# A change to a kernel

A Trainium2 kernel in Tile for eight cores. Each change is traced through the code before it is run; then its result is given, and at the end why.

## The inputs

From the reference program:

~~~python
D_MODEL = 1024
BATCH = 1
SEQ = 1024
DEPTH = 1
CONV_CH = D_MODEL
CONV_WIDTH = 31
N_HEADS = 16
HEAD_DIM = 64
ATTN_DIM = N_HEADS * HEAD_DIM
DILATION_GROUPS = ((128, 1), (512, 4), (2048, 16))
ATTN_BLOCK = 128
D_FF = 2816
FFN_CONV_WIDTH = 3
EPS = 1e-6
SPLITS = (2 * CONV_CH, 2 * CONV_CH + ATTN_DIM, 2 * CONV_CH + 2 * ATTN_DIM, 2 * CONV_CH + 3 * ATTN_DIM)
IN_COLS = 2 * CONV_CH + 3 * ATTN_DIM + 2 * D_MODEL
kernel_name = "hybrid_conformer_conv_dilated_attn_block"
_drawn_inputs = setup_float32
def setup_float32(seed: int = 0) -> dict:
    key = jax.random.key(0)
    ks = jax.random.split(key, 18)
    f32 = jnp.float32
    def nrm(k, shape, scale):
        return jax.random.normal(k, shape, f32) * scale
    return {
        'x': nrm(ks[0], (BATCH, SEQ, D_MODEL), 1.0),
        'norm1_g': 1.0 + nrm(ks[1], (DEPTH, D_MODEL), 0.1),
        'w_in': nrm(ks[2], (DEPTH, D_MODEL, IN_COLS), D_MODEL ** -0.5),
        'gate_b': nrm(ks[3], (DEPTH, 2 * D_MODEL), 0.02),
        'conv_w': nrm(ks[4], (DEPTH, CONV_WIDTH, CONV_CH), CONV_WIDTH ** -0.5),
        'conv_b': nrm(ks[5], (DEPTH, CONV_CH), 0.02),
        'conv_norm_g': 1.0 + nrm(ks[6], (DEPTH, CONV_CH), 0.1),
        'w_conv_out': nrm(ks[7], (DEPTH, CONV_CH, D_MODEL), CONV_CH ** -0.5),
        'q_norm_g': 1.0 + nrm(ks[8], (DEPTH, HEAD_DIM), 0.1),
        'k_norm_g': 1.0 + nrm(ks[9], (DEPTH, HEAD_DIM), 0.1),
        'w_attn_out': nrm(ks[10], (DEPTH, ATTN_DIM, D_MODEL), ATTN_DIM ** -0.5),
        'w_out': nrm(ks[11], (DEPTH, D_MODEL, D_MODEL), D_MODEL ** -0.5),
        'norm2_g': 1.0 + nrm(ks[12], (DEPTH, D_MODEL), 0.1),
        'w_up': nrm(ks[13], (DEPTH, D_MODEL, 2 * D_FF), D_MODEL ** -0.5),
        'ffn_conv_w': nrm(ks[14], (DEPTH, FFN_CONV_WIDTH, 2 * D_FF), FFN_CONV_WIDTH ** -0.5),
        'ffn_conv_b': nrm(ks[15], (DEPTH, 2 * D_FF), 0.02),
        'w_down': nrm(ks[16], (DEPTH, D_FF, D_MODEL), D_FF ** -0.5),
    }
def setup_float32(seed=0):
    import zlib
    import numpy as np
    out = dict(_drawn_inputs(seed))
    spreads = {}
    factors = {'gate_b': 8.0, 'conv_b': 4.126, 'q_norm_g': 4.121, 'k_norm_g': 3.58, 'ffn_conv_b': 4.043}
    for name, (base, spread) in spreads.items():
        noise = np.random.default_rng([zlib.crc32(name.encode()), seed]).standard_normal(out[name].shape)
        drawn = base * np.exp(spread * noise) if base else spread * noise
        out[name] = __import__('jax').numpy.asarray(drawn.astype(out[name].dtype))
    for name, factor in factors.items():
        out[name] = (out[name] * factor).astype(out[name].dtype)
    return out
def setup_inputs():
    return {k: jnp.asarray(v).astype(jnp.bfloat16) for k, v in setup_float32(0).items()}
~~~

## The kernel

This version passes the check below. Lines that stand in the diff are not repeated here, as marked.

~~~python
import numpy as np
from concourse import mybir, bass, masks
from concourse.libnrt import (TRN2_NUM_CORES_PER_NODE, PhysicalAddress, get_dma_mask_from_physical, logical_to_physical_core_id)
BF = mybir.dt.bfloat16
F32 = mybir.dt.float32
ACT = mybir.ActivationFunctionType
ALU = mybir.AluOpType
G = [list(range(8))]
NODE = TRN2_NUM_CORES_PER_NODE
ALL = ("core_a", "core_b", "hbm")
def input_shard_spec():
    return {"conv_w": (None, None, ALL), "conv_b": (None, ALL)}
def chip_plan(node):
    phys_of = [logical_to_physical_core_id(lg, node, trn_type="TRN2") for lg in range(NODE)]
    progs = {}
    for lg, ps in enumerate(phys_of):
        first = lg - lg % 8
        progs[ps] = (lg % 8, tuple((pd, get_dma_mask_from_physical(ps, pd)) for pd in phys_of[first:first + 8]))
    return progs
def attn_table():
    r = np.arange(128)[:, None]
    c = np.arange(1024)[None, :]
    dist = r + 896 - c
    cnt = ((dist >= 0) & (dist <= 128)).astype(np.float64)
    cnt += (dist >= 0) & (dist <= 512) & (dist % 4 == 0)
    cnt += (dist >= 0) & (dist % 16 == 0)
    h = np.arange(16)
    slope = 2.0 ** (-8.0 * (h + 1) / 16)
    t = np.log(np.maximum(cnt, 1))[None] - slope[:, None, None] * dist[None]
    return np.where(cnt[None] > 0, t, -1e30).astype(np.float32)
def kernel(tc, ins, outs):
    nc = tc.nc
    out = outs[0]
    x = ins["x"][0]
    w_in = ins["w_in"][0]
    tbl = nc.inline_tensor(attn_table(), name="attn_tbl")
# ... lines 37 to 51 stand in the diff
        nc.vector.memset(ones[:], 1.0 / 1024)
        bones = cst.tile([128, 128], BF, name="bones")
        nc.vector.memset(bones[:], 0.0)
        nc.vector.memset(bones[0:64, 0:64], 1.0 / 64)
# ... lines 56 to 96 stand in the diff
        nc.gpsimd.dma_start(out=vs[28:29, 64:128], in_=ins["k_norm_g"][:, :])
        nc.gpsimd.dma_start(out=vs[8:16, :], in_=ins["norm2_g"][0].rearrange("(k p) -> k p", p=128))
        nc.gpsimd.dma_start(out=vs[16:24, :], in_=ins["conv_norm_g"][0].rearrange("(k p) -> k p", p=128))
# ... lines 100 to 111 stand in the diff
        nc.gpsimd.dma_start(out=fw[:, 0, :], in_=ins["ffn_conv_w"][0, 0:2].rearrange("t (k p) -> (t k) p", p=128))
        nc.gpsimd.dma_start(out=fw[0:44, 1, :], in_=ins["ffn_conv_w"][0, 2:3].rearrange("t (k p) -> (t k) p", p=128))
        nc.gpsimd.dma_start(out=fw[44:88, 1, :], in_=ins["ffn_conv_b"][0].rearrange("(k p) -> k p", p=128))
        def ldw2(name):
            ws = []
            src = ins[name][0].rearrange("(k p) c -> p k c", p=128)
            for hf in range(2):
                w = wslot([128, 4, 1024])
# ... lines 120 to 127 stand in the diff
        def ld_up(c):
            w = wslot([128, 8, 2, 256])
            src = ins["w_up"][0].rearrange("(k p) (v c) -> p k v c", p=128, v=2)
            for v in range(2):
                nc.sync.dma_start(out=w[:, :, v, :], in_=src[:, :, v, 256 * c:256 * c + 256])
            wu.append(w)
        def ld_dn(c):
            n = min(4, 22 - 4 * c)
            w = wslot([128, 4, 1024])
            nc.sync.dma_start(out=w[:, 0:n], in_=ins["w_down"][0].rearrange("(k p) c -> p k c", p=128)[:, 4 * c:4 * c + n, :])
            wd.append(w)
        for c in range(11):
            ld_up(c)
# ... lines 141 to 348 stand in the diff
                nc.vector.scalar_tensor_tensor(c2[:, v, :], pu[:, v, 0:128], fcol[:, j:j + 1], c0[:, v, :], ALU.mult, ALU.add)
            sg = rp.tile([128, 128], F32, tag="sg", name="sg", bufs=4)
# ... lines 351 to 369 stand in the diff
~~~

## The check

Each version is built for the chip and then run in the instruction-level simulator with its race detector on. The run must end, and the outputs must be finite and agree with the reference within bounds. A version can fail by a data race, a semaphore race, a deadlock, NaN or inf, wrong values, a read of memory that it has not written, or a refusal by the build. The simulator fills memory that was never written with NaN and refuses most reads of bytes that still belong to an earlier tile. Tile gives a tile its slot at its first write; tiles of one tag take their slots in the order in which the code first writes them, while other ready work may be reordered; a deadlock over slots is found when the kernel is built.

## Change 1, to the kernel above

~~~diff
--- before.py
+++ after.py
@@ -37,15 +37,16 @@
     hmk = np.ones((8, 128, 1), np.float32)
     hmk[0] = 0
     hmt = nc.inline_tensor(hmk, name="halo_mask")
-    plans = [chip_plan(0), chip_plan(1)]
-    same = plans[0] == plans[1]
     pid = nc.sync.partition_id()
     pidg = nc.gpsimd.partition_id()
-    with tc.sbuf_pool(name="cst", bufs=1) as cst, tc.psum_pool(name="ps", bufs=1) as psp:
-        def psa(shape, dt=F32):
-            return psp.tile(shape, dt, tag="a", name="psa", bufs=4)
-        def pss(shape, dt=F32):
-            return psp.tile(shape, dt, tag="s", name="pss", bufs=2)
+    EN = mybir.EngineType
+    with tc.sbuf_pool(name="cst", bufs=1) as cst, tc.psum_pool(name="ps", bufs=1) as psp, \
+            tc.manual_schedule(engines={EN.PE, EN.Activation, EN.DVE}):
+        def pst(tag, shape, dt=F32):
+            return psp.tile(shape, dt, tag=tag, name="p" + tag, bufs=2)
+        nc.scalar.preload_act_table_set("natural_log_exp_and_others")
+        vs = cst.tile([128, 128], BF, name="vs")
+        nc.gpsimd.dma_start(out=vs[0:8, :], in_=ins["norm1_g"][0].rearrange("(k p) -> k p", p=128))
         ident = cst.tile([128, 128], BF, name="ident")
         masks.make_identity(nc, ident[:])
         ones = cst.tile([128, 128], BF, name="ones")
@@ -56,41 +57,46 @@
         nc.vector.memset(bones[64:128, 64:128], 1.0 / 64)
         epst = cst.tile([128, 1], F32, name="epst")
         nc.vector.memset(epst[:], 1e-6)
-        vs = cst.tile([128, 128], BF, name="vs")
         fw = cst.tile([88, 2, 128], BF, name="fw")
-        cols = cst.tile([128, 60], F32, name="cols")
+        cw = cst.tile([32, 128], BF, name="cw")
+        nc.gpsimd.memset(cw[:], 0.0)
+        cols = cst.tile([128, 32], F32, name="cols")
         fcol = cst.tile([128, 176], F32, name="fcol")
         hm = cst.tile([128, 1], F32, name="hm")
         xown = cst.tile([128, 1024], BF, name="xown")
         xhal = cst.tile([2, 1024], BF, name="xhal")
         xoT = cst.tile([128, 8, 130], F32, name="xoT")
-        sA = cst.tile([128, 8, 390], BF, name="sA")
-        rA = cst.tile([128, 8, 390], BF, name="rA")
-        sB = cst.tile([128, 8, 130], BF, name="sB")
-        rB = cst.tile([128, 8, 130], BF, name="rB")
+        sC = cst.tile([128, 8, 130], BF, name="sC")
+        rC = cst.tile([128, 8, 130], BF, name="rC")
+        sB = cst.tile([128, 8, 390], BF, name="sB")
+        rB = cst.tile([128, 8, 390], BF, name="rB")
+        sB4 = sB[:].rearrange("p d (a c) -> p d a c", a=3)
+        rB4 = rB[:].rearrange("p d (a c) -> p d a c", a=3)
+        nc.gpsimd.memset(sB4[:, 0, :, 0:2], 0.0)
+        nc.gpsimd.memset(sC[:, 0, 0:2], 0.0)
+        csq = cst.tile([128, 8, 130], BF, name="csq")
+        cg = cst.tile([128, 8, 130], BF, name="cg")
+        cs = cst.tile([128, 8, 130], BF, name="cs")
         wp = tc.sbuf_pool(name="wp", bufs=1)
         wpool = wp.__enter__()
         def wslot(shape):
-            return wpool.tile(shape, BF, tag="w", name="w", bufs=10)
+            return wpool.tile(shape, BF, tag="w", name="w", bufs=9)
         p1 = tc.sbuf_pool(name="p1", bufs=1)
         pp = p1.__enter__()
-        nc.gpsimd.dma_start(out=vs[0:8, :], in_=ins["norm1_g"][0].rearrange("(k p) -> k p", p=128))
-        xt = [pp.tile([128, 1024], BF, tag="x", name="x", bufs=3) for i in range(8)]
+        xt = [pp.tile([128, 1024], BF, tag="x", name="x", bufs=5) for i in range(8)]
         w1 = [pp.tile([128, 8, 128], BF, name=f"w1_{s}") for s in range(7)]
         def ldx(i):
             nc.sync.dma_start(out=xt[i][:], in_=x[128 * i:128 * i + 128, :])
         def ldw(s):
             nc.sync.dma_start(out=w1[s][:], in_=w_in[:, bass.ds(pid * 128 + 1024 * s, 128)].rearrange("(k p) c -> p k c", p=128))
-        for i in range(3):
+        ldx(0)
+        ldw(4)
+        ldx(1)
+        ldw(2)
+        ldx(2)
+        ldw(3)
+        for i in range(3, 8):
             ldx(i)
-        ldw(2)
-        ldx(3)
-        ldw(3)
-        ldw(4)
-        for i in range(4, 8):
-            ldx(i)
-        ldw(0)
-        ldw(1)
         nc.gpsimd.dma_start(out=vs[27:28, 0:64], in_=ins["q_norm_g"][:, :])
         nc.gpsimd.dma_start(out=vs[27:28, 64:128], in_=ins["q_norm_g"][:, :])
         nc.gpsimd.dma_start(out=vs[28:29, 0:64], in_=ins["k_norm_g"][:, :])
@@ -100,12 +106,12 @@
         nc.gpsimd.dma_start(out=vs[24:25, :], in_=ins["gate_b"][:, bass.ds(pidg * 128, 128)])
         nc.gpsimd.dma_start(out=vs[25:26, :], in_=ins["gate_b"][:, bass.ds(pidg * 128 + 1024, 128)])
         nc.gpsimd.dma_start(out=vs[26:27, :], in_=ins["conv_b"][:, :])
-        nc.gpsimd.dma_start(out=vs[29:60, :], in_=ins["conv_w"][0])
+        nc.gpsimd.dma_start(out=cw[0:31, :], in_=ins["conv_w"][0])
         T = [pp.tile([128, 1024], F32, name=f"T{h}") for h in range(2)]
         for h in range(2):
             nc.sync.dma_start(out=T[h][:], in_=tbl[bass.ds(pid * 2 + h, 1)].rearrange("o r c -> (o r) c"))
-        ldw(5)
-        ldw(6)
+        for s in (1, 0, 5, 6):
+            ldw(s)
         nc.sync.dma_start(out=xown[:], in_=x[bass.ds(pid * 128, 128), :])
         nc.sync.dma_start(out=xhal[:], in_=x[bass.ds(((pid + 7) & 7) * 128 + 126, 2), :])
         nc.sync.dma_start(out=hm[:], in_=hmt[bass.ds(pid, 1)].rearrange("o p c -> (o p) c"))
@@ -120,8 +126,8 @@
                 nc.sync.dma_start(out=w[:], in_=src[:, 4 * hf:4 * hf + 4, :])
                 ws.append(w)
             return ws
+        w_co = ldw2("w_conv_out")
         w_ao = ldw2("w_attn_out")
-        w_co = ldw2("w_conv_out")
         w_o = ldw2("w_out")
         wu = []
         wd = []
@@ -141,208 +147,355 @@
             if c % 2 == 1:
                 ld_dn(c // 2)
         ld_dn(5)
-        pv0 = psa([128, 8], BF)
-        nc.tensor.transpose(pv0[:], vs[0:8, :], ident[0:8, 0:8])
-        g1 = cst.tile([128, 8], F32, name="g1")
-        nc.vector.tensor_copy(g1[:], pv0[:])
         hT = [pp.tile([128, 8, 512], BF, name=f"hT{h}") for h in range(2)]
         ss = pp.tile([128, 8], F32, name="ss")
         rst = pp.tile([128, 8], F32, name="rst")
-        for i in range(8):
+        g1 = cst.tile([128, 8], F32, name="g1")
+        def xa(i):
             sc = pp.tile([128, 1024], BF, tag="sc", name="sc", bufs=1)
             nc.scalar.activation(sc[:], xt[i][:], ACT.Square, accum_out=ss[:, i:i + 1])
             nc.scalar.activation(rst[:, i:i + 1], ss[:, i:i + 1], ACT.Ln, bias=epst[:], scale=1.0 / 1024)
             nc.scalar.activation(rst[:, i:i + 1], rst[:, i:i + 1], ACT.Exp, scale=-0.5)
+        def xb(i):
             xs = pp.tile([128, 1024], BF, tag="xs", name="xs", bufs=2)
             nc.vector.tensor_scalar(xs[:], xt[i][:], rst[:, i:i + 1], None, ALU.mult)
-            pt = psa([128, 8, 128], BF)
+            pt = pst("s", [128, 8, 128], BF)
             for k in range(8):
                 nc.tensor.transpose(pt[:, k, :], xs[:, 128 * k:128 * k + 128], ident[:])
             nc.vector.tensor_tensor(hT[i // 4][:, :, 128 * (i % 4):128 * (i % 4) + 128], pt[:],
                                     g1[:].unsqueeze(2).to_broadcast([128, 8, 128]), ALU.mult)
-        pv = psa([128, 60], BF)
-        nc.tensor.transpose(pv[:, 0:60], vs[0:60, :], ident[0:60, 0:60])
-        nc.vector.tensor_copy(cols[:], pv[:])
-        gq = cst.tile([128, 1], F32, name="gq")
-        nc.vector.tensor_scalar(gq[:], cols[:, 27:28], 0.125, None, ALU.mult)
-        gk = cols[:, 28:29]
-        hb = cst.tile([128, 2], F32, name="hb")
-        nc.vector.tensor_scalar(hb[:], cols[:, 24:26], 0.5, None, ALU.mult)
-        def zmm(s, hf):
-            p = psa([128, 512])
+        def zmm(s, hf, p):
             for k in range(8):
                 nc.tensor.matmul(p[:], w1[s][:, k, :], hT[hf][:, k, :], start=(k == 0), stop=(k == 7))
-            return p
-        qk = [[pp.tile([128, 512], BF, name=f"qk{j}{hf}") for hf in range(2)] for j in range(2)]
+        def vmm(i, p):
+            for k in range(8):
+                nc.tensor.matmul(p[:, i % 4, :], hT[i // 4][:, k, 128 * (i % 4):128 * (i % 4) + 128], w1[4][:, k, :], start=(k == 0), stop=(k == 7))
+        def zmm1(s, i, p):
+            c = slice(128 * (i % 4), 128 * (i % 4) + 128)
+            for k in range(8):
+                nc.tensor.matmul(p[:, c], w1[s][:, k, :], hT[i // 4][:, k, c], start=(k == 0), stop=(k == 7))
+        pv0 = pst("t", [128, 8], BF)
+        nc.tensor.transpose(pv0[:], vs[0:8, :], ident[0:8, 0:8])
+        nc.vector.tensor_copy(g1[:], pv0[:])
         V = [pp.tile([128, 4, 2, 65], BF, name=f"V{hf}") for hf in range(2)]
         for hf in range(2):
             nc.gpsimd.memset(V[hf][:, :, :, 64:65], 1.0)
-        for hf in range(2):
+        qk = [[pp.tile([128, 512], BF, name=f"qk{j}{hf}") for hf in range(2)] for j in range(2)]
+        gq = cst.tile([128, 1], F32, name="gq")
+        gk = cols[:, 28:29]
+        hb = cst.tile([128, 2], F32, name="hb")
+        cgs = cst.tile([128, 8], F32, name="cgs")
+        WP = cst.tile([128, 4, 4, 2], F32, name="WP")
+        cwr = cst.tile([32, 4, 4, 32], BF, name="cwr")
+        I4 = cst.tile([128, 32], BF, name="I4")
+        Wc = cst.tile([128, 32, 32], BF, name="Wc")
+        def smalls():
+            pv = pst("t", [128, 64], BF)
+            nc.tensor.transpose(pv[:, 0:29], vs[0:29, :], ident[0:29, 0:29])
+            nc.vector.tensor_copy(cols[:, 0:29], pv[:, 0:29])
+            nc.vector.tensor_scalar(gq[:], cols[:, 27:28], 0.125, None, ALU.mult)
+            nc.vector.tensor_scalar(hb[:], cols[:, 24:26], 0.5, None, ALU.mult)
+            nc.vector.tensor_scalar(cgs[:], cols[:, 16:24], 0.5, None, ALU.mult)
+            for b in range(4):
+                nc.vector.tensor_copy(cwr[:, b], cw[:, 32 * b:32 * b + 32].unsqueeze(1).to_broadcast([32, 4, 32]))
+            pw = pst("t", [128, 4, 4, 4, 2], BF)
+            for b in range(4):
+                nc.tensor.transpose(pw[:, b].rearrange("p m g r -> p (m g r)"), cwr[:, b].rearrange("p g c -> p (g c)"), ident[0:32, 0:32])
+            for g in range(4):
+                nc.vector.tensor_scalar(WP[32 * g:32 * g + 32], pw[32 * g:32 * g + 32, :, :, g, :], 0.5, None, ALU.mult)
+                nc.gpsimd.tensor_copy(I4[32 * g:32 * g + 32, :], ident[32 * g:32 * g + 32, 32 * g:32 * g + 32])
+            nc.gpsimd.tensor_tensor(Wc[:], I4[:].unsqueeze(1).to_broadcast([128, 32, 32]),
+                                    WP[:].rearrange("p b m r -> p (b m r)").unsqueeze(2).to_broadcast([128, 32, 32]), ALU.mult)
+        def vev(hf, p):
+            nc.scalar.activation(V[hf][:, :, :, 0:64], p[:].rearrange("p i (h d) -> p i h d", h=2), ACT.Copy)
+        def qksq(p):
+            sq = pp.tile([128, 512], BF, tag="sq", name="sq", bufs=2)
+            nc.scalar.activation(sq[:], p[:], ACT.Square)
+            return sq
+        def qkn(hf, ps_, sqs):
+            pm = pst("s", [128, 1024])
             for j in range(2):
-                p = zmm(2 + j, hf)
-                sq = pp.tile([128, 512], BF, tag="sq", name="sq", bufs=2)
-                nc.scalar.activation(sq[:], p[:], ACT.Square)
-                pm = psa([128, 512])
-                nc.tensor.matmul(pm[:], bones[:], sq[:], start=True, stop=True)
-                rq = pp.tile([128, 512], F32, tag="rq", name="rq", bufs=2)
-                nc.scalar.activation(rq[:], pm[:], ACT.Ln, bias=epst[:])
-                nc.scalar.activation(rq[:], rq[:], ACT.Exp, scale=-0.5)
-                nc.vector.scalar_tensor_tensor(qk[j][hf][:], p[:], gq[:] if j == 0 else gk, rq[:], ALU.mult, ALU.mult)
-            pvv = psa([128, 4, 128])
-            for i in range(4):
-                for k in range(8):
-                    nc.tensor.matmul(pvv[:, i, :], hT[hf][:, k, 128 * i:128 * i + 128], w1[4][:, k, :], start=(k == 0), stop=(k == 7))
-            nc.scalar.activation(V[hf][:, :, :, 0:64], pvv[:].rearrange("p i (h d) -> p i h d", h=2), ACT.Copy)
-        O = pp.tile([128, 8, 128], BF, name="O")
-        for i in range(7, -1, -1):
+                nc.tensor.matmul(pm[:, 512 * j:512 * j + 512], bones[:], sqs[j][:], start=True, stop=True)
+            rq = pp.tile([128, 1024], F32, tag="rq", name="rq", bufs=1)
+            nc.scalar.activation(rq[:], pm[:], ACT.Ln, bias=epst[:])
+            nc.scalar.activation(rq[:], rq[:], ACT.Exp, scale=-0.5)
+            for j in range(2):
+                nc.vector.scalar_tensor_tensor(qk[j][hf][:], ps_[j][:], gq[:] if j == 0 else gk, rq[:, 512 * j:512 * j + 512], ALU.mult, ALU.mult)
+        for i in range(8):
+            xa(i)
+        q0 = pst("f", [128, 512])
+        k0 = pst("f", [128, 512])
+        v0 = pst("t", [128, 4, 128])
+        xb(0)
+        xb(1)
+        for i in range(4):
+            vmm(i, v0)
+            zmm1(2, i, q0)
+            zmm1(3, i, k0)
+            xb(i + 2)
+        smalls()
+        sq0 = [qksq(q0), qksq(k0)]
+        vev(0, v0)
+        xb(6)
+        q1 = pst("t", [128, 512])
+        xb(7)
+        zmm(2, 1, q1)
+        qkn(0, (q0, k0), sq0)
+        k1 = pst("f", [128, 512])
+        zmm(3, 1, k1)
+        sq1 = [qksq(q1), qksq(k1)]
+        v1 = pst("t", [128, 4, 128])
+        for i in range(4, 8):
+            vmm(i, v1)
+        qkn(1, (q1, k1), sq1)
+        vev(1, v1)
+        nc.scalar.preload_act_table_set("exp_and_others")
+        def scores(i):
             n = 128 * (i + 1)
+            s = [pst("s", [128, 1024]) for h in range(2)]
+            for hf in range(2):
+                m = min(512, n - 512 * hf)
+                if m > 0:
+                    for h in range(2):
+                        hs = slice(64 * h, 64 * h + 64)
+                        nc.tensor.matmul(s[h][:, 512 * hf:512 * hf + m], qk[0][i // 4][hs, 128 * (i % 4):128 * (i % 4) + 128],
+                                         qk[1][hf][hs, 0:m], start=True, stop=True)
             Ps = []
             for h in range(2):
-                hs = slice(64 * h, 64 * h + 64)
-                s = pss([128, 1024])
-                lq = qk[0][i // 4][hs, 128 * (i % 4):128 * (i % 4) + 128]
-                for hf in range(2):
-                    m = min(512, n - 512 * hf)
-                    if m > 0:
-                        nc.tensor.matmul(s[:, 512 * hf:512 * hf + m], lq, qk[1][hf][hs, 0:m], start=True, stop=True)
                 z = pp.tile([128, 1024], F32, tag="z", name="z", bufs=3)
                 mx = pp.tile([128, 1], F32, tag="mx", name="mx", bufs=4)
-                nc.vector.tensor_tensor_reduce(z[:, 0:n], s[:, 0:n], T[h][:, 1024 - n:1024], -1.0, 3e38, ALU.add, ALU.min, mx[:])
-                P = pp.tile([128, 1024], BF, tag="P", name="P", bufs=3)
+                nc.vector.tensor_tensor_reduce(z[:, 0:n], s[h][:, 0:n], T[h][:, 1024 - n:1024], -1.0, 3e38, ALU.add, ALU.min, mx[:])
+                P = pp.tile([128, 1024], BF, tag="P", name="P", bufs=4)
                 nc.scalar.activation(P[:, 0:n], z[:, 0:n], ACT.Exp, bias=mx[:], scale=-1.0)
                 Ps.append(P)
-            po = psa([128, 2, 65])
+            return Ps
+        def ptr(i, Ps):
+            PTs = []
             for h in range(2):
-                pt = psa([128, 8, 128], BF)
+                pt = pst("t", [128, 8, 128], BF)
                 for j in range(i + 1):
                     nc.tensor.transpose(pt[:, j, :], Ps[h][:, 128 * j:128 * j + 128], ident[:])
                 PT = pp.tile([128, 8, 128], BF, tag="PT", name="PT", bufs=3)
-                if h == 0:
+                if h == 0 and i not in (6, 5):
                     nc.vector.tensor_copy(PT[:, 0:i + 1], pt[:, 0:i + 1])
                 else:
                     nc.scalar.activation(PT[:, 0:i + 1], pt[:, 0:i + 1], ACT.Copy)
+                PTs.append(PT)
+            return PTs
+        def pvo(i, PTs):
+            po = pst("t", [128, 2, 65])
+            for h in range(2):
                 for j in range(i + 1):
-                    nc.tensor.matmul(po[:, h, :], PT[:, j, :], V[j // 4][:, j % 4, h, :], start=(j == 0), stop=(j == i))
+                    nc.tensor.matmul(po[:, h, :], PTs[h][:, j, :], V[j // 4][:, j % 4, h, :], start=(j == 0), stop=(j == i))
+            O = pp.tile([128, 128], BF, tag="O", name="O", bufs=2)
             rd = pp.tile([128, 2], F32, tag="rd", name="rd", bufs=2)
             nc.vector.reciprocal(rd[:], po[:, :, 64])
-            nc.vector.tensor_tensor(O[:, i, :].rearrange("p (h d) -> p h d", h=2), po[:, :, 0:64],
+            nc.vector.tensor_tensor(O[:].rearrange("p (h d) -> p h d", h=2), po[:, :, 0:64],
                                     rd[:].unsqueeze(2).to_broadcast([128, 2, 64]), ALU.mult)
-            pot = psa([128, 128], BF)
-            nc.tensor.transpose(pot[:], O[:, i, :], ident[:])
-            nc.vector.tensor_copy(sB[:, i, 2:130], pot[:])
+            return O
+        def oT(i, O):
+            pot = pst("t", [128, 128], BF)
+            nc.tensor.transpose(pot[:], O[:], ident[:])
+            nc.vector.tensor_copy(sB4[:, i, 0, 2:130], pot[:])
             if i < 7:
-                nc.vector.tensor_copy(sB[:, i + 1, 0:2], pot[:, 126:128])
-        nc.vector.memset(sB[:, 0, 0:2], 0.0)
-        nc.vector.memset(sA[:].rearrange("p d (a c) -> p d a c", a=3)[:, 0, :, 0:2], 0.0)
+                nc.vector.tensor_copy(sB4[:, i + 1, 0, 0:2], pot[:, 126:128])
         ag = pp.tile([128, 1056], BF, name="ag")
         nc.gpsimd.memset(ag[:, 0:30], 0.0)
-        for hf in range(2):
-            pg = zmm(1, hf)
+        nc.gpsimd.memset(ag[:, 1054:1056], 0.0)
+        X = [pp.tile([128, 4, 538], BF, name=f"X{h}") for h in range(2)]
+        nc.gpsimd.memset(X[0][96:128, :, 536:538], 0.0)
+        tgs = [None, None]
+        def gate_g(hf):
+            p = pst("f", [128, 512])
+            zmm(1, hf, p)
             tg = pp.tile([128, 512], BF, tag="tg", name="tg", bufs=2)
-            nc.scalar.activation(tg[:], pg[:], ACT.Tanh, scale=0.5)
-            pa_ = zmm(0, hf)
-            nc.vector.scalar_tensor_tensor(ag[:, 30 + 512 * hf:542 + 512 * hf], tg[:], 1.0, pa_[:], ALU.add, ALU.mult)
-        sA4 = sA[:].rearrange("p d (a c) -> p d a c", a=3)
-        for a in range(2):
-            for hf in range(2):
-                p = zmm(5 + a, hf)
-                nc.scalar.activation(sA4[:, 4 * hf:4 * hf + 4, 1 + a, 2:130], p[:].rearrange("p (d c) -> p d c", d=4), ACT.Tanh,
-                                     bias=hb[:, a:a + 1], scale=0.5)
-        dg = pp.tile([128, 31, 128], BF, name="dg")
-        for t in range(31):
-            nc.gpsimd.tensor_scalar(dg[:, t, :], ident[:], cols[:, 29 + t:30 + t], 0.5, ALU.mult, ALU.mult)
-        for hf in range(2):
-            p = psa([128, 512])
-            for t in range(31):
-                nc.tensor.matmul(p[:], dg[:, t, :], ag[:, 512 * hf + t:512 * hf + t + 512], start=(t == 0), stop=(t == 30))
-            nc.scalar.activation(sA4[:, 4 * hf:4 * hf + 4, 0, 2:130], p[:].rearrange("p (d c) -> p d c", d=4), ACT.Identity,
+            nc.scalar.activation(tg[:], p[:], ACT.Tanh, scale=0.5)
+            tgs[hf] = tg
+        def gate_a(hf):
+            p = pst("f", [128, 512])
+            zmm(0, hf, p)
+            nc.vector.scalar_tensor_tensor(ag[:, 30 + 512 * hf:542 + 512 * hf], tgs[hf][:], 1.0, p[:], ALU.add, ALU.mult)
+        def xcopy(hf):
+            for g in range(4):
+                n = 536 if g == 3 and hf == 0 else 538
+                for b in range(4):
+                    e = nc.gpsimd if b >= 2 else nc.vector
+                    e.tensor_copy(X[hf][32 * g:32 * g + 32, b, 0:n], ag[32 * b:32 * b + 32, 512 * hf + 2 * g:512 * hf + 2 * g + n])
+        def gates(a, hf):
+            p = pst("f", [128, 512])
+            zmm(5 + a, hf, p)
+            nc.scalar.activation(sB4[:, 4 * hf:4 * hf + 4, 1 + a, 2:130], p[:].rearrange("p (d c) -> p d c", d=4), ACT.Tanh,
+                                 bias=hb[:, a:a + 1], scale=0.5)
+            if hf == 1:
+                nc.vector.tensor_copy(sB4[:, 1:8, 1 + a, 0:2], sB4[:, 0:7, 1 + a, 128:130])
+        def conv(hf):
+            p = pst("f", [128, 512])
+            for m in range(8):
+                off = 8 * (m // 2) + m % 2
+                for b in range(4):
+                    nc.tensor.matmul(p[32 * b:32 * b + 32, :], Wc[:, 8 * b + m, :], X[hf][:, b, off:off + 512], start=(m == 0), stop=(m == 7))
+            nc.scalar.activation(sC[:, 4 * hf:4 * hf + 4, 2:130], p[:].rearrange("p (d c) -> p d c", d=4), ACT.Identity,
                                  bias=cols[:, 26:27])
-        nc.vector.tensor_copy(sA4[:, 1:8, :, 0:2], sA4[:, 0:7, :, 128:130])
-        for k4 in range(2):
-            px = psa([128, 4, 128], BF)
-            ph = psa([128, 4, 2], BF)
-            for k in range(4):
-                kk = 4 * k4 + k
-                nc.tensor.transpose(px[:, k, :], xown[:, 128 * kk:128 * kk + 128], ident[:])
-                nc.tensor.transpose(ph[:, k, :], xhal[:, 128 * kk:128 * kk + 128], ident[0:2, 0:2])
-            nc.vector.tensor_copy(xoT[:, 4 * k4:4 * k4 + 4, 2:130], px[:])
-            nc.vector.tensor_scalar(xoT[:, 4 * k4:4 * k4 + 4, 0:2], ph[:], hm[:], None, ALU.mult)
-        for a in range(2):
-            pf = psa([128, 88], BF)
-            nc.tensor.transpose(pf[:], fw[:, a, :], ident[0:88, 0:88])
-            nc.vector.tensor_copy(fcol[:, 88 * a:88 * a + 88], pf[:])
+            if hf == 1:
+                nc.vector.tensor_copy(sC[:, 1:8, 0:2], sC[:, 0:7, 128:130])
         def a2a(dst, src):
             with tc.collective(replica_groups=G, shared_outs=[dst[:]], sems=1) as cc:
                 n = cc.remote_dma_broadcast_einops(dst[:], src[:], remote_sem=cc.sems[0], rearrange="R P S F -> S P R F")
                 cc.wait_inc(cc.sems[0], n, acquire=[dst[:]])
+        def xoT_():
+            for k4 in range(2):
+                px = pst("t", [128, 4, 128], BF)
+                ph = pst("t", [128, 4, 2], BF)
+                for k in range(4):
+                    kk = 4 * k4 + k
+                    nc.tensor.transpose(px[:, k, :], xown[:, 128 * kk:128 * kk + 128], ident[:])
+                    nc.tensor.transpose(ph[:, k, :], xhal[:, 128 * kk:128 * kk + 128], ident[0:2, 0:2])
+                nc.vector.tensor_copy(xoT[:, 4 * k4:4 * k4 + 4, 2:130], px[:])
+                nc.vector.tensor_scalar(xoT[:, 4 * k4:4 * k4 + 4, 0:2], ph[:], hm[:], None, ALU.mult)
+            for a in range(2):
+                pf = pst("t", [128, 88], BF)
+                nc.tensor.transpose(pf[:], fw[:, a, :], ident[0:88, 0:88])
+                nc.vector.tensor_copy(fcol[:, 88 * a:88 * a + 88], pf[:])
+        rc = cst.tile([128, 130], F32, name="rc")
+        def ms_of(sq, tag):
+            pm = pst(tag, [128, 130])
+            for k in range(8):
+                nc.tensor.matmul(pm[:], ones[:], sq[:, k, :], start=(k == 0), stop=(k == 7))
+            return pm
+        def conv_norm1():
+            nc.vector.tensor_tensor(csq[:], rC[:], rC[:], ALU.mult)
+            nc.vector.tensor_tensor(cg[:], rC[:], cgs[:].unsqueeze(2).to_broadcast([128, 8, 130]), ALU.mult)
+            return ms_of(csq, "f")
+        def newton(pm, y):
+            I32 = mybir.dt.int32
+            v = cst.tile([128, 130], F32, name="nv")
+            t = cst.tile([128, 130], F32, name="nt")
+            nc.vector.tensor_scalar(v[:], pm[:], 1e-6, None, ALU.add)
+            nc.vector.tensor_scalar(t[:].bitcast(I32), v[:].bitcast(I32), 1, None, ALU.logical_shift_right)
+            nc.vector.tensor_scalar(y[:].bitcast(I32), t[:].bitcast(I32), -1, 0x5f3759df, ALU.mult, ALU.add)
+            for it in range(2):
+                nc.vector.tensor_tensor(t[:], y[:], y[:], ALU.mult)
+                nc.vector.scalar_tensor_tensor(t[:], t[:], -0.5, v[:], ALU.mult, ALU.mult)
+                nc.vector.scalar_tensor_tensor(y[:], t[:], 1.5, y[:], ALU.add, ALU.mult)
+        def conv_norm2():
+            for lo in (0, 4):
+                sl = slice(lo, lo + 4)
+                nc.vector.tensor_tensor(cg[:, sl], cg[:, sl], rc[:].unsqueeze(1).to_broadcast([128, 4, 130]), ALU.mult)
+                th = csq
+                nc.scalar.activation(th[:, sl], cg[:, sl], ACT.Tanh)
+                nc.vector.scalar_tensor_tensor(cs[:, sl], th[:, sl], 1.0, cg[:, sl], ALU.add, ALU.mult)
+        gate_g(0)
+        Ps = scores(7)
+        gate_a(0)
+        Op = None
+        for i in range(7, -1, -1):
+            if i == 7:
+                xcopy(0)
+            if i == 6:
+                gate_g(1)
+                gate_a(1)
+            if i == 5:
+                xcopy(1)
+                gates(0, 0)
+            if i == 4:
+                conv(0)
+            if i == 3:
+                conv(1)
+                a2a(rC, sC)
+            if i == 2:
+                gates(0, 1)
+            if i == 1:
+                gates(1, 0)
+                xoT_()
+            if i == 0:
+                gates(1, 1)
+                pmc = conv_norm1()
+            nPs = scores(i - 1) if i > 0 else None
+            PTs = ptr(i, Ps)
+            if Op is not None:
+                oT(i + 1, Op)
+            Op = pvo(i, PTs)
+            Ps = nPs
+        oT(0, Op)
         a2a(rB, sB)
-        a2a(rA, sA)
+        newton(pmc, rc)
+        conv_norm2()
+        nc.scalar.preload_act_table_set("natural_log_exp_and_others")
         p1.__exit__(None, None, None)
         p2 = tc.sbuf_pool(name="p2", bufs=1)
         rp = p2.__enter__()
-        rA4 = rA[:].rearrange("p d (a c) -> p d a c", a=3)
         GR = ((0, 3), (3, 6), (6, 8))
+        cnt = [0]
+        def psr(shape):
+            cnt[0] += 1
+            return pst("ft"[cnt[0] % 2], shape)
         def proj(w, rhs, cb):
             for lo, hi in GR:
-                p = psa([128, 3, 130])
-                for m in range(lo, hi):
-                    for k in range(8):
-                        nc.tensor.matmul(p[:, m - lo, :], w[k // 4][:, k % 4, 128 * m:128 * m + 128], rhs[:, k, :], start=(k == 0), stop=(k == 7))
+                p = psr([128, 3, 130])
+                for ks in (range(0, 6), range(6, 8)):
+                    for m in range(lo, hi):
+                        for k in ks:
+                            nc.tensor.matmul(p[:, m - lo, :], w[k // 4][:, k % 4, 128 * m:128 * m + 128], rhs(k), start=(k == 0), stop=(k == 7))
                 cb(lo, hi, p[:, 0:hi - lo, :])
-        yb = rp.tile([128, 8, 130], BF, name="yb")
-        proj(w_ao, rB, lambda lo, hi, p: nc.vector.scalar_tensor_tensor(
-            yb[:, lo:hi], rA4[:, lo:hi, 2, :], 1.0, p, ALU.add, ALU.mult))
-        csq = rp.tile([128, 8, 130], BF, name="csq")
-        nc.vector.tensor_tensor(csq[:], rA4[:, :, 0, :], rA4[:, :, 0, :], ALU.mult)
-        cg = rp.tile([128, 8, 130], BF, name="cg")
-        nc.vector.tensor_tensor(cg[:], rA4[:, :, 0, :], cols[:, 16:24].unsqueeze(2).to_broadcast([128, 8, 130]), ALU.mult)
-        def rstd_of(sq, name):
-            pm = psa([128, 130])
-            for k in range(8):
-                nc.tensor.matmul(pm[:], ones[:], sq[:, k, :], start=(k == 0), stop=(k == 7))
-            r = rp.tile([128, 130], F32, name=name)
-            nc.scalar.activation(r[:], pm[:], ACT.Ln, bias=epst[:])
-            nc.scalar.activation(r[:], r[:], ACT.Exp, scale=-0.5)
-            return r
-        rc = rstd_of(csq, "rc")
-        ca = rp.tile([128, 8, 130], BF, name="ca")
-        nc.vector.tensor_tensor(ca[:], cg[:], rc[:].unsqueeze(1).to_broadcast([128, 8, 130]), ALU.mult)
-        cs = rp.tile([128, 8, 130], BF, name="cs")
-        nc.scalar.activation(cs[:], ca[:], ACT.Silu)
+        yt = rp.tile([128, 8, 130], BF, name="yt")
         y = rp.tile([128, 8, 130], BF, name="y")
-        def ya_cb(lo, hi, p):
-            t = rp.tile([128, 3, 130], BF, tag="yt", name="yt", bufs=2)
-            nc.vector.scalar_tensor_tensor(t[:, 0:hi - lo], rA4[:, lo:hi, 1, :], 1.0, p, ALU.add, ALU.mult)
-            nc.vector.tensor_tensor(y[:, lo:hi], t[:, 0:hi - lo], yb[:, lo:hi], ALU.add)
-        proj(w_co, cs, ya_cb)
         x2 = rp.tile([128, 8, 130], F32, name="x2")
         xsq = rp.tile([128, 8, 130], BF, name="xsq")
         xg = rp.tile([128, 8, 130], F32, name="xg")
         x2b = rp.tile([128, 8, 128], BF, name="x2b")
+        h2 = rp.tile([128, 8, 130], BF, name="h2")
+        def yb_cb(lo, hi, p):
+            t = rp.tile([128, 3, 130], BF, tag="yt2", name="yt2", bufs=2)
+            nc.vector.scalar_tensor_tensor(t[:, 0:hi - lo], rB4[:, lo:hi, 2, :], 1.0, p, ALU.add, ALU.mult)
+            nc.vector.tensor_tensor(y[:, lo:hi], t[:, 0:hi - lo], yt[:, lo:hi], ALU.add)
         def o_cb(lo, hi, p):
             nc.vector.scalar_tensor_tensor(x2[:, lo:hi], p, 0.5, xoT[:, lo:hi], ALU.mult, ALU.add)
             nc.scalar.activation(xsq[:, lo:hi], x2[:, lo:hi], ACT.Square)
-            nc.gpsimd.tensor_tensor(xg[:, lo:hi], x2[:, lo:hi], cols[:, 8 + lo:8 + hi].unsqueeze(2).to_broadcast([128, hi - lo, 130]), ALU.mult)
-        proj(w_o, y, o_cb)
-        r2 = rstd_of(xsq, "r2")
-        h2 = rp.tile([128, 8, 130], BF, name="h2")
-        nc.vector.tensor_tensor(h2[:], xg[:], r2[:].unsqueeze(1).to_broadcast([128, 8, 130]), ALU.mult)
-        nc.vector.tensor_copy(x2b[:], x2[:, :, 2:130])
+            e = nc.vector if lo == 6 else nc.gpsimd
+            e.tensor_tensor(xg[:, lo:hi], x2[:, lo:hi], cols[:, 8 + lo:8 + hi].unsqueeze(2).to_broadcast([128, hi - lo, 130]), ALU.mult)
+        proj(w_co, lambda k: cs[:, k, :], lambda lo, hi, p: nc.vector.scalar_tensor_tensor(
+            yt[:, lo:hi], rB4[:, lo:hi, 1, :], 1.0, p, ALU.add, ALU.mult))
+        proj(w_ao, lambda k: rB4[:, k, 0, :], yb_cb)
+        proj(w_o, lambda k: y[:, k, :], o_cb)
+        pm2 = ms_of(xsq, "f")
+        r2 = rp.tile([128, 130], F32, name="r2")
+        nc.scalar.activation(r2[:], pm2[:], ACT.Ln, bias=epst[:])
+        nc.scalar.activation(r2[:], r2[:], ACT.Exp, scale=-0.5)
+        nc.scalar.preload_act_table_set("silu_and_others")
+        for lo, hi in GR:
+            nc.vector.tensor_tensor(h2[:, lo:hi], xg[:, lo:hi], r2[:].unsqueeze(1).to_broadcast([128, hi - lo, 130]), ALU.mult)
+        nc.gpsimd.tensor_copy(x2b[:], x2[:, :, 2:130])
         act = rp.tile([128, 22, 128], BF, name="act")
-        pd = pss([128, 1024])
-        def down(t):
-            for hf in range(2):
-                nc.tensor.matmul(pd[:, 512 * hf:512 * hf + 512], act[:, t, :], wd[t // 4][:, t % 4, 512 * hf:512 * hf + 512],
-                                 start=(t == 0), stop=False)
+        o = rp.tile([128, 1024], BF, name="o")
+        PIECES = ((0, 512), (512, 768), (768, 1024))
+        gt = [rp.tile([128, 8, b - a], BF, name=f"g{a}") for a, b in PIECES]
+        pds = [pst("s", [128, 512]), pst("s", [128, 2, 512])]
+        pdv = [pds[0][:], pds[1][:, 0, 0:256], pds[1][:, 1, 0:256]]
+        def down(t, j):
+            a, b = PIECES[j]
+            nc.tensor.matmul(pdv[j], act[:, t, :], wd[t // 4][:, t % 4, a:b], start=(t == 0), stop=False)
+        def resid(j):
+            a, b = PIECES[j]
+            for k in range(a // 128, b // 128):
+                nc.tensor.matmul(pdv[j][:, 128 * k - a:128 * k - a + 128], x2b[:, k, :], ident[:], start=False, stop=True)
+        def finish(j, eng):
+            a, b = PIECES[j]
+            h = (a + b) // 2
+            nc.scalar.activation(o[:, a:h], pdv[j][:, 0:h - a], ACT.Copy)
+            nc.vector.tensor_copy(o[:, h:b], pdv[j][:, h - a:b - a])
+            with tc.collective(replica_groups=G, shared_outs=[gt[j][:]], sems=1) as cc:
+                n = cc.remote_dma_broadcast_einops(gt[j][:], o[:, a:b], remote_sem=cc.sems[0], repeat="R p f -> S p R f")
+                cc.wait_inc(cc.sems[0], n, acquire=[gt[j][:]])
+            eng.dma_start(out=out[0].rearrange("(r p) d -> p r d", p=128)[:, :, a:b], in_=gt[j][:])
         for p in range(22):
-            pu = psa([128, 2, 130])
+            pu = psr([128, 2, 130])
             for v in range(2):
                 for k in range(8):
                     nc.tensor.matmul(pu[:, v, :], wu[p // 2][:, k, v, 128 * (p % 2):128 * (p % 2) + 128], h2[:, k, :],
                                      start=(k == 0), stop=(k == 7))
             c0 = rp.tile([128, 2, 128], F32, tag="c0", name="c0", bufs=4)
             c2 = rp.tile([128, 2, 128], F32, tag="c2", name="c2", bufs=4)
-            for v in range(2):
+            for v in (1, 0):
                 j = p + 22 * v
                 nc.scalar.activation(c0[:, v, :], pu[:, v, 2:130], ACT.Identity, scale=fcol[:, 88 + j:89 + j], bias=fcol[:, 132 + j:133 + j])
                 nc.vector.scalar_tensor_tensor(c0[:, v, :], pu[:, v, 1:129], fcol[:, 44 + j:45 + j], c0[:, v, :], ALU.mult, ALU.add)
@@ -351,19 +504,15 @@
             nc.scalar.activation(sg[:], c2[:, 1, :], ACT.Silu)
             nc.gpsimd.tensor_tensor(act[:, p, :], c2[:, 0, :], sg[:], ALU.mult)
             if p >= 3:
-                down(p - 3)
+                down(p - 3, 0)
         for t in (19, 20, 21):
-            down(t)
-        for k in range(8):
-            nc.tensor.matmul(pd[:, 128 * k:128 * k + 128], x2b[:, k, :], ident[:], start=False, stop=(k % 4 == 3))
-        o = rp.tile([128, 1024], BF, name="o")
-        nc.scalar.activation(o[:, 0:512], pd[:, 0:512], ACT.Copy)
-        nc.vector.tensor_copy(o[:, 512:1024], pd[:, 512:1024])
-        g = rp.tile([128, 8, 1024], BF, name="g")
-        with tc.collective(replica_groups=G, shared_outs=[g[:]], sems=1) as cc:
-            n = cc.remote_dma_broadcast_einops(g[:], o[:], remote_sem=cc.sems[0], repeat="R p f -> S p R f")
-            cc.wait_inc(cc.sems[0], n, acquire=[g[:]])
-        for i in range(4):
-            nc.sync.dma_start(out=out[0].rearrange("(r p) d -> p r d", p=128)[:, 2 * i:2 * i + 2], in_=g[:, 2 * i:2 * i + 2])
+            down(t, 0)
+        resid(0)
+        finish(0, nc.sync)
+        for j in (1, 2):
+            for t in range(22):
+                down(t, j)
+            resid(j)
+            finish(j, nc.sync)
         p2.__exit__(None, None, None)
         wp.__exit__(None, None, None)
~~~

### Trace

1. The hunks in order.
   - Head: `plans`/`same` go. `manual_schedule` covers PE, Activation and DVE. PSUM tags `a`(4)/`s`(2) become `f`/`s`/`t`, two slots each.
   - Constants: `cw`, `cols` cut to 32, `sC/rC` [8,130], `sB/rB` [8,390], and `csq`, `cg`, `cs`. `w` goes from 10 to 9 slots and `x` from 3 to 5. Loads are reordered.
   - Weights: `w_co` is loaded before `w_ao`.
   - Attention body: split into functions. The convolution goes from 31 diagonal matmuls to 8 steps × 4 blocks over `X` and `Wc`.
   - Exchange: `a2a(rC, sC)` early, `a2a(rB, sB)` late. `newton` replaces Ln/Exp for the conv norm.
   - Tail: `proj` gets a split k loop, and the output goes in three `PIECES` with three broadcasts.

2. PSUM space. Tag `s` holds [128,1024] F32, two banks, times two slots: 4 banks. `f` holds one bank twice. `t` holds at most [128,8,128] BF = 2 KiB, twice. That is 8 banks of 8. `pds[1]` is [128,2,512] F32 = 4 KiB, which fits an `s` slot, and `psr([128,3,130])` is 1560 B, one bank.

3. Can the fixed order on PE, ACT and DVE deadlock over `x`? `xa(0)` to `xa(7)` come first on ACT, and `xt[5]` needs a slot. `xt[0]` is freed by `xs` in `xb(0)` on DVE, which needs only `rst[:, 0:1]` from the first ACT trip. `xb(1)` and `xb(2)` free the next two. PE work before `xb(2)` needs w1[4], w1[2] and w1[3], all issued on sync before `ldx(3)`. No cycle.

4. Tags `t` and `f` in the projection phase. `v0` holds one `t` slot until `vev(0, v0)`. `pv` and then `pw` pass through the other, each freed by DVE copies already in order. `q1` follows `pw`, and `v1` takes what `vev(0)` left. `k1` in `f` waits for `qkn(0)` on DVE, whose matmuls precede `zmm(3, 1, k1)` on PE. In the attention loop the `t` order is pt, pt, pot (from i=6 on), po, with px, ph and pf of `xoT_()` ahead of them at i=1, and each is emptied by an earlier DVE or ACT line. This closes.

5. Convolution arithmetic. `pw` splits the 32 transposed taps as `m g r`, so t = 8m'+2g+r. `X[32g+c, b, j]` is `ag[32b+c, 512hf+2g+j]`, and `off = 8*(m//2) + m%2` is 8m'+r. The sum 2g+8m'+r is tap t. Tap 31 exists only through `nc.gpsimd.memset(cw[:], 0.0)`, so its weight is 0.
   The last read is column 25+511 = 536 of 538. For g=3, hf=0 the copy stops at 536, and `memset(X[0][96:128, :, 536:538], 0.0)` supplies the rest. For hf=1 the copy reaches ag 512+6+538 = 1056, and 1054:1056 is set to zero. All bytes are written.

6. Do the four interleaved accumulation groups of `conv` harm each other? Their outputs are `p[32 * b:32 * b + 32, :]`, one quadrant each. The Trainium skill's PSUM page says that groups in different quadrants of one bank are independent. They do not.

7. `zmm1(2, i, q0)` starts four groups in one bank at columns 128·i. Each runs k=0..7 before the next starts, so a later start clears bits only of a finished group, and data stays. `vmm` is the same.

8. Exchange buffers. `sC[:, 0, 0:2]` is memset, `2:130` comes from the two `conv` calls, and `sC[:, 1:8, 0:2]` from the copy at hf=1, before `a2a(rC, sC)` at i=3. `sB4` slot 0 is filled by `oT(7)` to `oT(0)`, and slots 1 and 2 by the four `gates` calls, all before `a2a(rB, sB)`. Every part is written.

9. `newton`: the shift acts on raw bits. The multiply by -1 and add of 0x5f3759df run in fp32, so the guess is rounded by tens of units, harmless before two iterations. `conv_norm2` uses 0.5 from `cgs`, and (tanh(u)+1)·u with u half the argument is silu. Correct.

10. `proj`, the new loop: `for ks in (range(0, 6), range(6, 8)):` outside `for m in range(lo, hi):`, with `start=(k == 0)` and output `p[:, m - lo, :]`. All three m regions (bytes 0–519, 520–1039, 1040–1559) lie in one bank and all 128 partitions. Does a start for m=1 touch m=0, still open?
    Trip by trip for group (0, 3):
    - m=0, k=0 clears the bank's bits and overwrites columns 0–129; k=1..5 add.
    - m=1, k=0 clears the bits of the whole bank again, m=0's included; k=1..5 add in columns 130–259.
    - m=2, k=0 clears once more; k=1..5 add in columns 260–389.
    - Second pass, m=0, k=6, `start=False`: its bits are clear, so it overwrites the sum of k=0..5; k=7 adds.
    - m=1, k=6 likewise overwrites; m=2 still has its bits and adds correctly.

    The PSUM page states exactly this: `first_mm` clears the whole 2 KiB bank on the written quadrants, and the first group's next matmul without it overwrites its partial sum with no error raised. The earlier loop finished all k for one m before the next m, so its groups never overlapped.

11. Extent of step 10. In (0,3) and (3,6) two of three channel blocks keep only k=6,7; in (6,8), m=6 does and m=7 is right. Five of eight blocks lose six of eight contraction terms, in `w_co`, `w_ao` and `w_o` alike. The values stay finite. `x2` is then wrong by a large part of the attention and convolution branch, and the feed-forward block reads it.

12. The tail. `down` and `resid` for piece 0 use one bank with a single start at t=0. Pieces 1 and 2 have a bank each through `pds[1][:, 0, 0:256]` and `pds[1][:, 1, 0:256]`. `resid` runs after t=0 set the bits, so on the chip it adds. The `o` ranges are disjoint.

13. SBUF. `w` loses 8192 B. The constants grow by about 11 KiB (`csq`, `cg`, `cs`, `Wc`, `cwr` and the newton tiles) and p1 by about 5 KiB (`x`, `P` and `X` against `dg`, less the smaller `O`). Adding every tag at its full size gives roughly 215 KiB, above the skill's approximate 208 KiB. The printed lines do not show how the pools reserve untagged tiles or the exact limit, so this stays an open risk of a build refusal.

14. Weighing. Step 10 is certain on every schedule: PE runs those matmuls in code order, and the bits follow that order. On the chip, by the PSUM page, it gives finite wrong sums and no error. The space question of step 13 would come earlier if the limit binds, but it rests on unseen allocator behaviour. Slots, buffers and conv indexing closed. The forecast is wrong values from the interleaved groups in `proj`.

Verdict before the run: it gives wrong values (chance of passing: 6 in 100).

### Result

The version was refused by the build.

~~~text
ValueError: Not enough space for pool "p1" with 105.3125 kb per partition, max_allocated=0 in MemoryType.SB. There was 97.90625 kb per partition left
Pool allocated at kernel.py:101
~~~

## Why change 1 failed

Another version passed the same check. Against the failing version (the hunks that bear on the fault; 4 others are left out):

~~~diff
--- before.py
+++ after.py
@@ -80,11 +80,21 @@
         wp = tc.sbuf_pool(name="wp", bufs=1)
         wpool = wp.__enter__()
         def wslot(shape):
-            return wpool.tile(shape, BF, tag="w", name="w", bufs=9)
+            return wpool.tile(shape, BF, tag="w", name="w", bufs=10)
         p1 = tc.sbuf_pool(name="p1", bufs=1)
         pp = p1.__enter__()
-        xt = [pp.tile([128, 1024], BF, tag="x", name="x", bufs=5) for i in range(8)]
         w1 = [pp.tile([128, 8, 128], BF, name=f"w1_{s}") for s in range(7)]
+        T = [pp.tile([128, 1024], F32, name=f"T{h}") for h in range(2)]
+        hT = [pp.tile([128, 8, 512], BF, name=f"hT{h}") for h in range(2)]
+        ss = pp.tile([128, 8], F32, name="ss")
+        rst = pp.tile([128, 8], F32, name="rst")
+        V = [pp.tile([128, 4, 2, 65], BF, name=f"V{hf}") for hf in range(2)]
+        qk = [[pp.tile([128, 512], BF, name=f"qk{j}{hf}") for hf in range(2)] for j in range(2)]
+        sqt = [pp.tile([128, 512], BF, name=f"sq{j}") for j in range(2)]
+        rqt = pp.tile([128, 1024], F32, name="rq")
+        px_ = tc.sbuf_pool(name="px", bufs=1)
+        xp = px_.__enter__()
+        xt = [xp.tile([128, 1024], BF, name=f"x{i}") for i in range(8)]
         def ldx(i):
             nc.sync.dma_start(out=xt[i][:], in_=x[128 * i:128 * i + 128, :])
         def ldw(s):
@@ -147,17 +156,14 @@
             if c % 2 == 1:
                 ld_dn(c // 2)
         ld_dn(5)
-        hT = [pp.tile([128, 8, 512], BF, name=f"hT{h}") for h in range(2)]
-        ss = pp.tile([128, 8], F32, name="ss")
-        rst = pp.tile([128, 8], F32, name="rst")
         g1 = cst.tile([128, 8], F32, name="g1")
         def xa(i):
-            sc = pp.tile([128, 1024], BF, tag="sc", name="sc", bufs=1)
+            sc = xp.tile([128, 1024], BF, tag="sc", name="sc", bufs=1)
             nc.scalar.activation(sc[:], xt[i][:], ACT.Square, accum_out=ss[:, i:i + 1])
             nc.scalar.activation(rst[:, i:i + 1], ss[:, i:i + 1], ACT.Ln, bias=epst[:], scale=1.0 / 1024)
             nc.scalar.activation(rst[:, i:i + 1], rst[:, i:i + 1], ACT.Exp, scale=-0.5)
         def xb(i):
-            xs = pp.tile([128, 1024], BF, tag="xs", name="xs", bufs=2)
+            xs = xp.tile([128, 1024], BF, tag="xs", name="xs", bufs=2)
             nc.vector.tensor_scalar(xs[:], xt[i][:], rst[:, i:i + 1], None, ALU.mult)
             pt = pst("s", [128, 8, 128], BF)
             for k in range(8):
@@ -234,16 +238,19 @@
             zmm1(3, i, k0)
             xb(i + 2)
         smalls()
-        sq0 = [qksq(q0), qksq(k0)]
+        sq0 = [qksq(q0, 0), qksq(k0, 1)]
         vev(0, v0)
         xb(6)
         q1 = pst("t", [128, 512])
         xb(7)
+        px_.__exit__(None, None, None)
+        pa_ = tc.sbuf_pool(name="pa", bufs=1)
+        pp = pa_.__enter__()
         zmm(2, 1, q1)
         qkn(0, (q0, k0), sq0)
         k1 = pst("f", [128, 512])
         zmm(3, 1, k1)
-        sq1 = [qksq(q1), qksq(k1)]
+        sq1 = [qksq(q1, 0), qksq(k1, 1)]
         v1 = pst("t", [128, 4, 128])
         for i in range(4, 8):
             vmm(i, v1)
@@ -421,6 +428,7 @@
         newton(pmc, rc)
         conv_norm2()
         nc.scalar.preload_act_table_set("natural_log_exp_and_others")
+        pa_.__exit__(None, None, None)
         p1.__exit__(None, None, None)
         p2 = tc.sbuf_pool(name="p2", bufs=1)
         rp = p2.__enter__()
@@ -435,7 +443,7 @@
                 for ks in (range(0, 6), range(6, 8)):
                     for m in range(lo, hi):
                         for k in ks:
-                            nc.tensor.matmul(p[:, m - lo, :], w[k // 4][:, k % 4, 128 * m:128 * m + 128], rhs(k), start=(k == 0), stop=(k == 7))
+                            nc.tensor.matmul(p[:, m - lo, :], w[k // 4][:, k % 4, 128 * m:128 * m + 128], rhs(k), start=(m == lo and k == 0), stop=(m == hi - 1 and k == 7))
                 cb(lo, hi, p[:, 0:hi - lo, :])
         yt = rp.tile([128, 8, 130], BF, name="yt")
         y = rp.tile([128, 8, 130], BF, name="y")
~~~

The build runs out of SBUF when it places pool `p1`, while `cst` and `wp` are still open. Each tag takes its slots times its size. Rounding tiles to 32 bytes makes the sum match the message: `p1` is 107840 B, or 105.3125 KiB. Its largest parts are `hT` 16384, `w1` 14336, `z` 12288, `x` with `bufs=5` 10240, `X` 8640, `T` 8192 and `P` 8192.

`cst` is 38848 B and nine `w` slots of 8192 B are 73728 B. The message leaves 97.90625 KiB, or 100256 B, so the shortfall is 7584 B. The first kernel, counted the same way, had about 832 B spare. The change added 11296 B to `cst` and 5312 B to `p1`, and gave back only 8192 B from `w`.

The rule comes from the message, and the SBUF page supports it with about 208 KiB usable per partition.

The repair is a cure. `xt`, `sc` and `xs` go to `px`, closed after `xb(7)`. `pa` then opens for the tiles allocated after that point, so the two never coexist. `p1` plus `pa` is 51328 + 40128 = 91456 B, against about 92064 B left even with `w` back at `bufs=10`.

On a chip. The build refuses this version, so no program exists and nothing reaches a chip.

The trace in hindsight. Step 13 reached the cause and dropped it. Its total, "roughly 215 KiB, above the skill's approximate 208 KiB", is right: 38848 + 73728 + 107840 = 220416 B, or 215.25 KiB. Its growth figures also hold. It then called the result "an open risk" because pool reservation was unseen, and step 14 ranked it below step 10.

An excess of about 7 KiB is no rounding doubt. All the shapes were printed, and `p1` was entered before `p1.__exit__`, with `cst` and `wp` open around it. The first kernel offered a calibration: it passes with under 1 KiB spare by the same count, so a net growth of 8416 B cannot fit.

Step 10's fault in `proj` agrees with the PSUM page's `first_mm` rule, but it was not run: the build stopped first. The passing version does not have it, since only the first matmul of a bank now carries `start=(m == lo and k == 0)`.

To carry over. When a change adds tiles to SBUF pools that are open together, sum every tag as slots times padded size and calibrate the limit on the version that passes. An overrun of several KiB is a build refusal, ranked ahead of any fault that would only appear at run time.
